# A change to a kernel

A Trainium2 kernel in raw Bass for eight cores. Each change is traced through the code before it is run; then its result is given, and at the end why.

## The inputs

From the reference program:

~~~python
D_MODEL = 2048
BATCH = 1
SEQ = 256
DEPTH = 1
GRID_W = 64
CTX_LEN = 256
CHUNK = 64
EPS = 1e-6
A_HEADS = 16
A_DK = 128
A_DV = 128
A_KW = A_HEADS * A_DK
A_VW = A_HEADS * A_DV
B_HEADS = 4
B_DK = 256
B_DV = 512
B_KW = B_HEADS * B_DK
B_VW = B_HEADS * B_DV
B_RANK = 16
GATE_NORMALIZER = 16.0
IN_COLS = (A_KW, A_VW, A_KW, A_KW, A_VW, B_KW, B_KW, B_VW, B_RANK, B_RANK, B_VW, D_MODEL, D_MODEL)
N_IN = sum(IN_COLS)
kernel_name = 'hgrn2_gla_parallel_prefix_dit_block'
_drawn_inputs = setup_inputs
def setup_inputs(seed: int = 0) -> dict:
    key = jax.random.key(seed)
    ks = jax.random.split(key, 20)
    f32 = jnp.float32
    nrm = lambda k, shape, s: jax.random.normal(k, shape, f32) * s
    return {
        'x': nrm(ks[0], (BATCH, SEQ, D_MODEL), 1.0),
        'c': nrm(ks[1], (BATCH, D_MODEL), 1.0),
        'ctx': nrm(ks[2], (BATCH, CTX_LEN, D_MODEL), 1.0),
        'c_ctx': nrm(ks[3], (D_MODEL,), 1.0),
        'w_ada': nrm(ks[4], (DEPTH, D_MODEL, 3 * D_MODEL), 0.5 * D_MODEL ** -0.5),
        'b_ada': nrm(ks[5], (DEPTH, 3 * D_MODEL), 0.01),
        'norm_g': 1.0 + nrm(ks[6], (DEPTH, D_MODEL), 0.1),
        'w_in': nrm(ks[7], (DEPTH, D_MODEL, N_IN), D_MODEL ** -0.5),
        'hgrn_lb_logits': nrm(ks[8], (DEPTH + 1, 2 * A_KW), 0.5),
        'gla_w_gk': nrm(ks[9], (DEPTH, 2, B_RANK, B_KW), B_RANK ** -0.5),
        'gla_b_gk': nrm(ks[10], (DEPTH, 2, B_KW), 0.1),
        'hgrn_onorm_g': 1.0 + nrm(ks[11], (DEPTH, A_VW), 0.1),
        'gla_onorm_g': 1.0 + nrm(ks[12], (DEPTH, B_VW), 0.1),
        'w_pa': nrm(ks[13], (DEPTH, A_VW, D_MODEL), A_VW ** -0.5),
        'w_pb': nrm(ks[14], (DEPTH, B_VW, D_MODEL), B_VW ** -0.5),
        'w_out': nrm(ks[15], (DEPTH, D_MODEL, D_MODEL), D_MODEL ** -0.5),
        'final_norm_g': 1.0 + nrm(ks[16], (D_MODEL,), 0.1),
    }
def setup_inputs(seed=0):
    import zlib
    import numpy as np
    out = dict(_drawn_inputs(seed))
    spreads = {}
    factors = {'ctx': 2.765,
     'c_ctx': 4.201,
     'b_ada': 7.567,
     'gla_w_gk': 3.548,
     'gla_b_gk': 8.0,
     'hgrn_onorm_g': 5.324,
     'gla_onorm_g': 5.276}
    for name, (base, spread) in spreads.items():
        noise = np.random.default_rng([zlib.crc32(name.encode()), seed]).standard_normal(out[name].shape)
        drawn = base * np.exp(spread * noise) if base else spread * noise
        out[name] = __import__('jax').numpy.asarray(drawn.astype(out[name].dtype))
    for name, factor in factors.items():
        out[name] = (out[name] * factor).astype(out[name].dtype)
    return out
~~~

## The kernel

This version passes the check below. Parts that the changes do not touch are left out, as marked.

~~~python
from contextlib import ExitStack
import numpy as np
import concourse.bass as bass
import concourse.mybir as mybir
from concourse.bass_utils import run_bass_kernel_spmd
F32 = mybir.dt.float32
F32R = mybir.dt.float32r
U32 = mybir.dt.uint32
ALU = mybir.AluOpType
ACT = mybir.ActivationFunctionType
CORES = 8
P = 128
D = 2048
KT = D // P
SEQ = 256
CTX = 256
GRID_W = 64
HALF_W = GRID_W // 2
OWN = SEQ // CORES
MID = 128
EITHER = SEQ - OWN - MID
SLOTS = SEQ + CTX
CTX0 = MID + EITHER
OWN0 = CTX0 + CTX
TILES = SLOTS // P
OWN_P = OWN0 % P
SIDE_BY_SIDE = ((slice(0, CTX0), slice(0, CTX0)), (slice(CTX0, SEQ), slice(OWN0, SLOTS)),
                (slice(SEQ, SLOTS), slice(CTX0, OWN0)))
LATENT_TILES = (0, 1, 3)
LATENTS = SEQ // P
A_HEADS = 16
B_HEADS = 4
B_DK = 256
B_TILES = B_HEADS * B_DK // P
HALF = SEQ // 2
RANK = 16
RPARTS = 3
EPS = 1e-6
GATE_NORMALIZER = 16.0
CH = D // 4
UNIT = 2048
A_LEVELS = OWN.bit_length() - 1
B_LEVELS = HALF.bit_length() - 1
RING = 5
LATE_RING = 8
SPARE = 5
SPARE_SLOT = RING + LATE_RING
SUMS = 4
FF_L = SLOTS - MID
NB = B_TILES * HALF
GROUPS = (("mod0", 16), ("mod1", 16), ("bq", 8), ("aq", 16), ("bg", 16), ("gate", 16), ("mb", 16), ("ag", 16),
          ("ma", 16), ("bv", 16), ("pb", 16), ("ai", 16), ("pa", 16), ("out", 16))
M_BANK = dict(zip([name for name, _ in GROUPS], (0, 1, 0, 1, 0, 1, 0, 1, 0, 1, 1, 0, 1, 0)))
M_BEFORE = {name: [M_BANK[n] for n, _ in GROUPS[:i]].count(M_BANK[name]) for i, (name, _) in enumerate(GROUPS)}
M_UNITS = [(name, kt) for name, n in GROUPS for kt in range(n)]
_MA, _PB = M_UNITS.index(("ma", 0)), M_UNITS.index(("pb", 0))
M_UNITS[_MA:_PB] = M_UNITS[_MA:_MA + KT // 2] + M_UNITS[_MA + KT:_PB] + M_UNITS[_MA + KT // 2:_MA + KT]
FIRST_UNIT = {name: M_UNITS.index((name, 0)) for name, _ in GROUPS}
LAST_UNIT = {name: M_UNITS.index((name, n - 1)) for name, n in GROUPS}
M_HEAD = FIRST_UNIT["aq"]
K_STEPS = B_TILES + 2 * A_HEADS
OUT_STEP = 3
LEV_STEP = OUT_STEP + B_TILES
UNPERM_STEP = LEV_STEP + B_LEVELS + 2
G_STEP = UNPERM_STEP + 1
G_PER_STEP = 3
G_STEPS = -(-KT // G_PER_STEP)
def units_in(k):
    return 4 if G_STEP <= k < G_STEP + G_STEPS else 3
STEP_UNITS, _u = [], M_HEAD
for _k in range(K_STEPS):
    STEP_UNITS.append(list(range(_u, _u + units_in(_k))))
    _u += len(STEP_UNITS[-1])
REST_UNITS = list(range(_u, len(M_UNITS)))
LEFT = FIRST_UNIT["ai"] - _u
LEFT_PER_LEVEL = -(-LEFT // (A_LEVELS + 1))
KEY_HALVES = B_TILES // 2
HALVES_AT = [KT + i for i in (4, 7, 10, 12, 14, 16, 18, 19)]
KEYS_COME = [KT + i for i in (1, 7, 11, 16)]
STREAM, USED_UP = [], []
# ... lines 81 to 86 left out
for _k in range(K_STEPS):
# ... lines 88 to 93 left out
    elif _k >= B_TILES:
        USED_UP.append((None, ("K", _k)))
    for _u in STEP_UNITS[_k]:
        STREAM.append(("M", _u))
        if _u == STEP_UNITS[-1][1]:
            USED_UP.append((RING, ("L", KT // 4 - 1)))
        USED_UP.append((None, ("M", _u)))
# ... lines 101 to 105 left out
PARTS_EARLY = sum(u < 2 * KT for u in HALVES_AT)
AT = {what: n for n, what in enumerate(STREAM)}
def places():
    def m_units(name):
        return [("M", FIRST_UNIT[name] + i) for i in range(KT)]
# ... lines 111 to 130 left out
PLACES = places()
def end_step(name):
    return [LAST_UNIT[name] in units for units in STEP_UNITS].index(True)
def splits(k):
    if k <= B_TILES:
        return [B_TILES + 1 + k] if k else []
    return [2 * k, 2 * k + 1] if k < K_STEPS else []
EARLY = 12
EARLY_STEP = B_TILES + 2 * EARLY + 1
BATCHES = ((0, EARLY), (EARLY, A_HEADS))
def side_steps(k):
    todo = []
    if k == 0:
        todo += [("bqT",), ("rankT",)]
    if k == 1:
        todo.append(("rankP",))
    if 2 <= k < B_TILES + 2:
        todo += [("pm", k - 2), ("z", k - 2)]
    if 1 <= k <= B_TILES:
        todo.append(("tp", k - 1))
    if OUT_STEP + 2 <= k <= LEV_STEP and (k - OUT_STEP) % 2 == 0:
        todo.append(("outT", (k - OUT_STEP) // 2 - 1))
    if OUT_STEP <= k < LEV_STEP:
        todo.append(("out", k - OUT_STEP))
    if LEV_STEP <= k <= LEV_STEP + B_LEVELS:
        todo.append(("lev", k - LEV_STEP))
    if k == UNPERM_STEP - 1:
        todo.append(("ownT",))
    if k == UNPERM_STEP:
        todo.append(("unperm",))
    if G_STEP <= k < G_STEP + G_STEPS:
        todo += [("g", i) for i in range(G_PER_STEP * (k - G_STEP), min(KT + 1, G_PER_STEP * (k - G_STEP + 1)))]
    if EARLY_STEP <= k <= EARLY_STEP + A_LEVELS:
        todo.append(("alev", 0, k - EARLY_STEP))
    if k == end_step("aq") + 2:
        todo.append(("aqT",))
    if k == end_step("bv") + 2:
        todo.append(("obT",))
    if k >= B_TILES + 2 and k % 2 == 0:
        todo.append(("score", (k - B_TILES - 2) // 2))
    if k >= B_TILES + 3 and k % 2:
        todo.append(("scT", (k - B_TILES - 3) // 2))
    return todo
LAST_STEPS = [("score", A_HEADS - 1), ("scT", A_HEADS - 1)] + [("alev", 1, i) for i in range(A_LEVELS + 1)] + \
             [("ga", kt) for kt in range(KT + 1)] + [("oaT",), ("yT",), ("fold",)]
ALL_STEPS = [[("modT", 0), ("modT", 1)]] + [side_steps(k) for k in range(K_STEPS)] + [LAST_STEPS]
SHARED = {"pm": slice(0, SEQ), "outT": slice(SEQ, SEQ + P), "out": slice(SEQ + P, SEQ + 2 * P)}
SIGNALS = {[t for t in todo if t[0] in SHARED][-1] for todo in ALL_STEPS if any(t[0] in SHARED for t in todo)}
def bank_uses():
    uses, count = {}, dict.fromkeys("tbgakl", 0)
    def add(key, bank):
        uses[key] = (bank, count[bank])
        count[bank] += 1
    for todo in ALL_STEPS:
        shared = [t for t in todo if t[0] in SHARED]
        for step in todo:
# ... lines 187 to 211 left out
USE = bank_uses()
QUERIES = [("bqT",), ("aqT",)]
def strided(ap, offset, dims):
    return bass.AP(tensor=ap.tensor, offset=ap.offset + offset, ap=[list(ap.ap[0])] + [list(d) for d in dims])
class Carve:
    def __init__(self, tensor):
        self.tensor, self.at = tensor, 0
    def take(self, n, rows=P):
        self.at += n
        assert self.at <= self.tensor.shape[1], (self.at, self.tensor.shape)
        return self.tensor[0:rows, self.at - n:self.at]
def build_program():
    nc = bass.Bass("TRN2", target_bir_lowering=False)
    def dram(name, shape, dt=F32, kind="ExternalInput"):
        return nc.dram_tensor(name, list(shape), dt, kind=kind).ap()
# ... lines 227 to 246 left out
    B_GATE, B_GAIN, A_GAIN, X_OWN, FINAL = range(5)
    with ExitStack() as stack:
        def sb(name, shape, dt=F32, on=stack):
            return on.enter_context(nc.sbuf_tensor(name, list(shape), dt))
        def sem(name):
            return stack.enter_context(nc.semaphore(name))
        banks = [stack.enter_context(nc.psum_tensor(f"bank{i}", [P, CH], F32)) for i in range(8)]
# ... lines 254 to 388 left out
        def arrived(eng, what):
            slot, before, _ = PLACES[AT[what]]
            eng.wait_ge(raw_here[slot], 16 * (before + 1))
            return raw[slot]
        def bank_free(pe, key):
            bank, before = USE[key]
            if before:
                pe.wait_ge(bank_read[bank], before)
            return ps[bank]
        def bank_filled(eng, key):
            bank, before = USE[key]
            eng.wait_ge(bank_done[bank], before + 1)
            return ps[bank]
        def after_read(eng, key):
            bank, before = USE[key]
            eng.wait_ge(bank_read[bank], before + 1)
        def done_of(key):
            return bank_done[USE[key][0]]
        def read_of(key):
            return bank_read[USE[key][0]]
        def group_filled(eng, name):
            eng.wait_ge(m_used, LAST_UNIT[name] + 1)
            return ps_m[M_BANK[name]]
        def group_read(name):
            return m_read[M_BANK[name]]
        def queries_here(eng, name):
            eng.wait_ge(m_read[M_BANK[name]], M_BEFORE[name] + 1)
        def low_of(eng, t):
            return eng.tensor_tensor(sc_lo[:, t, :], sc_a[:, t, :], sc_hi[t].bitcast(F32), ALU.subtract)
        def ones(n):
            return strided(one_col, 0, [[0, n]])
        def pair_dims(s, n, offset=0):
            return [[s + offset, 2], [2 * s, n], [1, s]]
        SUM_LEVEL, LOW_LEVEL = 2, 4
# ... lines 423 to 448 left out
        CONSTS, LATE_CONSTS = 4, 6
# ... lines 450 to 454 left out
            def own_hidden(part):
                at = slice(part * KT // 2, (part + 1) * KT // 2)
                pool.wait_ge(h32_done, (part + 1) * KT // 2)
                pool.tensor_copy(h_own[:, at, :], xT[:, at, OWN0:SLOTS]).then_inc(own_done, 1)
# ... lines 459 to 496 left out
        def _(pe):
            def group_unit(u):
                name, kt = M_UNITS[u]
                bank = ps_m[M_BANK[name]]
                if kt == 0:
                    if M_BEFORE[name]:
                        pe.wait_ge(m_read[M_BANK[name]], M_BEFORE[name])
                    if name in ("mod0", "mod1", "gate"):
                        pe.wait_ge(c_act_done, 1)
                    elif name == "bv":
                        for k in (KT - 2, KT - 1):
                            after_read(pe, ("gM", k))
                    elif name in ("pb", "pa", "out"):
                        after_read(pe, ({"pb": "obT", "pa": "oaT", "out": "yT"}[name],))
                    elif name == "bq":
                        pe.wait_ge(own_done, 1)
                    elif name != "ai":
                        pe.wait_ge(own_done, 2)
                elif name == "bq" and kt == KT // 4:
                    pe.wait_ge(own_done, 2)
                w = arrived(pe, ("M", u))
                if name == "ai":
                    after_read(pe, ("gaM", kt))
                    for i in range(4):
                        for j in range(4):
                            head = 4 * j + i
                            mm = pe.matmul(bank[j * OWN:(j + 1) * OWN, i * P:(i + 1) * P],
                                           g_a[kt % SUMS][:, head * OWN:(head + 1) * OWN], w[:, head * P:(head + 1) * P],
                                           start=kt == 0 and i == 0, stop=kt == KT - 1, skip_group_check=True)
                elif name == "bq":
                    for part in range(2):
                        k = 2 * kt + part
                        at = part * (UNIT // 2)
                        for j in range(4):
                            mm = pe.matmul(bank[j * OWN:(j + 1) * OWN, 0:B_DK], h_own[:, k, :],
                                           w[:, at + j * B_DK:at + (j + 1) * B_DK], start=k == 0, stop=k == KT - 1)
                else:
                    for j in range(4):
                        if name in ("mod0", "mod1"):
                            lhs = c32[:, kt, :]
                        elif name == "gate":
                            lhs = strided(cc_act, kt, [[0, OWN]])
                        elif name == "bv":
                            lhs = g_b[:, kt, j * OWN:(j + 1) * OWN]
                        elif name in ("pb", "pa", "out"):
                            at = (kt % 4) * P + (kt // 4) * OWN
                            lhs = o_t[:, at:at + OWN]
                        else:
                            lhs = h_own[:, kt, :]
                        mm = pe.matmul(bank[j * OWN:(j + 1) * OWN, :], lhs, w[:, j * CH:(j + 1) * CH],
                                       start=kt == 0, stop=kt == KT - 1)
                mm.then_inc(m_used, 1)
# ... lines 549 to 567 left out
            def hidden_turned(kind, kt):
                key = (kind + "T", kt)
                pe.wait_ge(sum_ready if kind == "g" else tail_sum, kt + 1)
                bank = bank_free(pe, key)
                h_sum = h_sum_b[kt % G_PER_STEP] if kind == "g" else h_sum_a[:, kt, :]
                for t in range(TILES):
                    mm = pe.transpose(bank[:, t * P:(t + 1) * P], h_sum[:, t * P:(t + 1) * P], ident[:, :])
                mm.then_inc(done_of(key), 1)
            def weighted_sum(kind, kt):
# ... lines 577 to 582 left out
                mm.then_inc(done_of(key), 1)
            def side(step):
                kind, i = step[0], (step[1] if len(step) > 1 else None)
                if kind in ("bqT", "aqT", "obT", "oaT", "yT"):
# ... lines 587 to 612 left out
                elif kind == "pm":
                    after_read(pe, ("tp", i))
                    bank = bank_free(pe, step)
                    for t in range(LATENTS):
                        mm = pe.matmul(bank[:, SHARED[kind]], ktok[:, t * P:(t + 1) * P], perm[:, t, :], start=t == 0,
                                       stop=t == LATENTS - 1)
                    if step in SIGNALS:
                        mm.then_inc(done_of(step), 1)
                elif kind == "z":
                    if i == 0:
                        pe.wait_ge(gk_split, 1)
                        after_read(pe, ("rankP",))
                    for d in range(2):
                        bank = bank_free(pe, ("z", i, d))
                        pe.matmul(bank[:, :], gk[:, d, i * P:(i + 1) * P], rB[:, :], start=True,
                                  stop=True).then_inc(done_of(("z", i, d)), 1)
                elif kind == "out":
                    pe.wait_ge(ke_ready, i + 1)
                    bank = bank_free(pe, step)
                    for d in range(2):
                        for n in range(4):
                            keys = e_other[:, d, :] if n == 0 else e_ctx[:, d, (n - 1) * P:n * P]
                            mm = pe.matmul(bank[n * OWN:(n + 1) * OWN, SHARED[kind]], qe[:, d, :], keys, start=d == 0,
                                           stop=d == 1)
                    if step in SIGNALS:
                        mm.then_inc(done_of(step), 1)
                elif kind in ("outT", "ownT", "scT"):
                    after_read(pe, {"outT": lambda: ("out", 2 * i + 1), "ownT": lambda: ("lev", B_LEVELS),
                                    "scT": lambda: ("score", i)}[kind]())
                    bank = bank_free(pe, step)
                    src = sc_turn if kind == "scT" else own_turn
                    mm = pe.transpose(bank[:, SHARED.get(kind, slice(0, P))], src[:, :], ident[:, :])
                    if step in SIGNALS or kind != "outT":
                        mm.then_inc(done_of(step), 1)
                elif kind == "lev":
                    pe.wait_ge(lev_ready, i + 1)
                    bank = bank_free(pe, step)
                    q = q_lev_b if i else qB
                    for d in range(2):
                        for head in range(B_HEADS):
                            m = 2 * head + d
                            mm = pe.matmul(bank[head * OWN:(head + 1) * OWN, 0:P], q[:, m * OWN:(m + 1) * OWN],
                                           k_lev_b[:, m * HALF:(m + 1) * HALF], start=d == 0, stop=d == 1)
                    mm.then_inc(done_of(step), 1)
                elif kind == "unperm":
                    pe.wait_ge(perm_back_here, 16)
                    after_read(pe, ("ownT",))
                    bank = bank_free(pe, step)
                    for n in range(3):
                        for half, scores in enumerate((sc_own, sc_other)):
                            mm = pe.matmul(bank[:, n * P:(n + 1) * P], perm_back[:, half, n * P:(n + 1) * P], scores,
                                           start=half == 0, stop=half == 1)
                    mm.then_inc(done_of(step), 1)
                elif kind == "g":
                    if i == 0:
                        after_read(pe, ("unperm",))
                    if i < KT:
                        hidden_turned("g", i)
                    if i:
                        weighted_sum("g", i - 1)
                elif kind == "score":
                    pe.wait_ge(kp_ready, 2 * i + 2)
                    bank = bank_free(pe, step)
                    for d in range(2):
                        for t in range(1 - d, TILES):
                            at = slice((t - 1 + d) * P, (t + d) * P)
                            mm = pe.matmul(bank[t * OWN:(t + 1) * OWN, 0:P], q_dir[:, d, :], ext[d][:, at],
                                           start=d == 0 or t == 0, stop=d == 1)
                    mm.then_inc(done_of(step), 1)
                elif kind == "alev":
                    batch, i = step[1:]
                    pe.wait_ge(alev_ready, batch * (A_LEVELS + 1) + i + 1)
                    bank = bank_free(pe, step)
                    q = q_lev_a[i % 2] if i else qA
                    for head in range(*BATCHES[batch]):
                        at = slice(head * OWN, (head + 1) * OWN)
                        mm = pe.matmul(bank[OWN_P:P, at], k_lev_a[i % 2][:, at], q[:, at], start=True, stop=True)
                    mm.then_inc(done_of(step), 1)
                elif kind == "fold":
                    pe.wait_ge(fold_here, 16)
                    pe.wait_ge(z_sq, 1)
                    bank = bank_free(pe, step)
                    pe.matmul(bank[:, 0:1], fold, z_rstd, start=True, stop=True).then_inc(done_of(step), 1)
            def key_half(n, dst, half, first_slot=0):
                pe.wait_ge(lo_done, n + 1)
                for i in range(KT // 2):
                    kt = half * (KT // 2) + i
                    if n == 0:
                        pe.wait_ge(h_done, kt + 1)
                    hi, lo = w_hi[n % 2][:, i * P:(i + 1) * P], w_lo[n % 2][:, i * P:(i + 1) * P]
                    pe.matmul(dst, hi, h_hi[:, kt, first_slot:SLOTS], start=n < 2 * B_TILES and i == 0 or kt == 0,
                              stop=False)
                    pe.matmul(dst, hi, h_lo[:, kt, first_slot:SLOTS], start=False, stop=False)
                    mm = pe.matmul(dst, lo, h_hi[:, kt, first_slot:SLOTS], start=False,
                                   stop=n < 2 * B_TILES and i == KT // 2 - 1 or kt == KT - 1)
                mm.then_inc(half_used, 1)
            def rank_half(part):
                pe.wait_ge(wr_here, 16)
                pe.wait_ge(h_hi_done, (part + 1) * KT // 2)
                for kt in range(part * KT // 2, (part + 1) * KT // 2):
                    j = kt % 4
                    mm = pe.matmul(ps["a"][j * 2 * RANK:(j + 1) * 2 * RANK, :], wr_raw[:, kt * 2 * RANK:(kt + 1) * 2 * RANK],
                                   xT[:, kt, :], start=kt < 4, stop=kt >= KT - 4)
                mm.then_inc(rank_done, 1)
            XT_AT = 8
            for u in range(HALVES_AT[-1] + 1):
                if u in HALVES_AT:
                    n = HALVES_AT.index(u)
                    if n >= 2:
                        pe.wait_ge(part_done, n - 1)
                    else:
                        pe.wait_ge(xT_read, KT)
                    key_half(n, ps_k[n % 2][:, :], 0)
                    if n == 0:
                        rank_half(0)
                group_unit(u)
                for kt in range(2 * (u - XT_AT), 2 * (u - XT_AT) + 2):
                    if 0 <= kt < KT:
                        if kt == 0:
                            pe.wait_ge(consts, 16 * CONSTS)
                            pe.wait_ge(xn_done, TILES)
                        if kt >= 2:
                            pe.wait_ge(xT_read, kt - 1)
                        for t in range(TILES):
                            mm = pe.transpose(ps_k[kt % 2][:, t * P:(t + 1) * P], xs[:, t, kt * P:(kt + 1) * P],
                                              ident[:, :])
                        mm.then_inc(xT_done, 1)
                if u in (KT, 2 * KT):
                    turn_quarters(("modT", u // KT - 1), u // KT)
            rest = list(range(HALVES_AT[-1] + 1, M_HEAD))
            for u in rest[:2]:
                group_unit(u)
            rank_half(1)
            for u in rest[2:]:
                group_unit(u)
            pe.wait_ge(late_consts, 16 * LATE_CONSTS)
            pe.wait_ge(part_done, B_TILES)
            def decays_of(k):
                for step in side_steps(k):
                    if step[0] == "z":
                        side(step)
            for k in range(K_STEPS):
                bank = ps_k[k % 2]
                first_slot = MID if k >= B_TILES and (k - B_TILES) % 2 == 0 else 0
                dst = bank[:, 0:SLOTS - first_slot]
                if 2 <= k < B_TILES + 2:
                    pe.wait_ge(bk_read, k - 1)
                elif k >= B_TILES + 2:
                    pe.wait_ge(k_read, k - B_TILES - 1)
                if k < B_TILES:
                    key_half(B_TILES + k, dst, 1)
                    for n, u in enumerate(STEP_UNITS[k]):
                        if n == len(STEP_UNITS[k]) - 1:
                            decays_of(k)
                        group_unit(u)
                else:
                    for half in range(2):
                        key_half(2 * k + half, dst, half, first_slot)
                        if half == 0:
                            decays_of(k)
                    for u in STEP_UNITS[k]:
                        group_unit(u)
                for step in side_steps(k):
                    if step[0] != "z":
                        side(step)
            hidden_turned("ga", 0)
            side(("score", A_HEADS - 1))
            side(("scT", A_HEADS - 1))
            for i in range(A_LEVELS + 1):
                if i == 0:
                    pe.wait_ge(k_read, 2 * A_HEADS)
                side(("alev", 1, i))
                for u in REST_UNITS[:LEFT][LEFT_PER_LEVEL * i:LEFT_PER_LEVEL * (i + 1)]:
                    group_unit(u)
                if i == SUM_LEVEL:
                    pe.wait_ge(sc_hi_done, TILES - 1)
                    weighted_parts(0, range(TILES - 1), False)
                    hidden_turned("ga", 1)
            weighted_parts(1, range(TILES - 1), False)
            ai0 = FIRST_UNIT["ai"]
            pe.wait_ge(sc_done, 1)
            pe.wait_ge(sc_low_done, TILES - 1)
            for kt in range(1, KT + 2):
                if 2 <= kt < KT:
                    hidden_turned("ga", kt)
                if kt <= KT:
                    weighted_parts(kt - 1, range(TILES - 1 if kt <= 2 else 0, TILES), True)
                if kt >= 2:
                    group_unit(ai0 + kt - 2)
            side(("oaT",))
            for kt in range(KT):
                group_unit(FIRST_UNIT["pa"] + kt)
            side(("yT",))
            for kt in range(KT):
                group_unit(FIRST_UNIT["out"] + kt)
            side(("fold",))
        @block.scalar
        def _(act):
            act.dma_start(cc, cc_d).then_inc(c_here, 16)
            for t in range(TILES):
                act.dma_start(xs[:, t, :], x_d[t]).then_inc(x_here[t], 16)
            def split_hi(n):
                k, half = divmod(n, 2)
                w = arrived(act, ("K", k))
                if n >= 2:
                    act.wait_ge(half_used, n - 1)
                act.activation(w_hi[half][:, :], w[:, half * (UNIT // 2):(half + 1) * (UNIT // 2)],
                               ACT.Copy).then_inc(hi_done, 1)
            def inverse_root(dst, src, width):
                act.drain()
                act.activation(dst, src, ACT.Ln, bias=eps_col, scale=1.0 / width)
                act.drain()
                act.activation(dst, dst, ACT.Exp, scale=-0.5).then_inc(rstd_done, 1)
            act.wait_ge(c_here, 16)
            act.activation(cc_sig, cc, ACT.Sigmoid).then_inc(c_sig_done, 1)
            act.wait_ge(consts, 16 * CONSTS)
            act.wait_ge(lb_shifted, 1)
            act.activation(lbl, lbl, ACT.Exp).then_inc(lb_exp, 1)
            for t in range(TILES):
                act.wait_ge(x_here[t], 16)
                act.drain()
                act.activation(xT[:, t * 4:t * 4 + 4, :], xs[:, t, :].rearrange("p (k n) -> p k n", n=SLOTS),
                               ACT.Square, accum_out=ssq[:, t:t + 1])
            act.wait_ge(memset_done, 1)
            act.drain()
            act.activation(rstd0, ssq, ACT.Ln, bias=eps_col, scale=1.0 / D)
            act.drain()
            act.activation(rstd0, rstd0, ACT.Exp, scale=-0.5).then_inc(rstd0_done, 1)
            for kt in range(KT):
                act.wait_ge(xT_done, kt + 1)
                act.activation(xT[:, kt, :], ps_k[kt % 2][:, :], ACT.Copy).then_inc(xT_read, 1)
            def hidden_hi(kt):
                act.activation(xT[:, kt, CTX0:OWN0], xT[:, kt, CTX0:OWN0], ACT.Identity,
                               scale=mod[:, 1, 1, kt:kt + 1], bias=mod[:, 0, 1, kt:kt + 1])
                act.wait_ge(h32_done, kt + 1)
                act.drain()
                act.activation(h_hi[:, kt, :], xT[:, kt, :], ACT.Copy).then_inc(h_hi_done, 1)
            def keys_part(n):
                act.wait_ge(half_used, n + 1)
                if n == 0:
                    act.wait_ge(rank_done, 1)
                act.activation(k_part[n], ps_k[n % 2][:, :], ACT.Copy).then_inc(part_done, 1)
            for part in range(2):
                bank = group_filled(act, f"mod{part}")
                act.activation(m_tmp, bank[:, :], ACT.Copy).then_inc(group_read(f"mod{part}"), 1)
                act.drain().then_inc(tmp_ready, 1)
                bank = bank_filled(act, ("modT", part))
                act.activation(ada_cols, bank[:, :], ACT.Copy).then_inc(read_of(("modT", part)), 1)
                act.wait_ge(mod_ready, part + 1)
                k0 = part * KT // 2
                if part == 0:
                    split_hi(0)
                    for kt in range(KT // 2):
                        hidden_hi(kt)
                    act.wait_ge(own_done, 1)
                    act.wait_ge(h_done, KT // 2)
                    for n in range(PARTS_EARLY):
                        split_hi(n + 1)
                        keys_part(n)
                    split_hi(PARTS_EARLY + 1)
                else:
                    for kt in range(k0, KT):
                        hidden_hi(kt)
                        if kt % 2:
                            n = PARTS_EARLY + (kt - k0) // 2
                            if n < B_TILES - 1:
                                keys_part(n)
                            if n + 2 < B_TILES:
                                split_hi(n + 2)
                    keys_part(B_TILES - 1)
            act.wait_ge(late_consts, 16 * LATE_CONSTS)
            split_hi(B_TILES)
            act.wait_ge(rank_done, 2)
            for to, at in SIDE_BY_SIDE:
                mm = act.activation(r_raw[:, to], ps["a"][:, at], ACT.Copy)
            mm.then_inc(rank_read, 1)
            split_hi(B_TILES + 1)
            bank = group_filled(act, "bq")
            act.activation(m_tmp[:, 0:B_DK], bank[:, 0:B_DK], ACT.Copy)
            act.drain().then_inc(tmp_ready, 1)
            act.wait_ge(gk_here, 16 * 2 * RPARTS)
            act.wait_ge(own_done, 2)
            act.activation(gk[:, :, :], gk_raw, ACT.Copy).then_inc(gk_hi_done, 1)
            def keys_in(k):
                act.drain()
                bank = ps_k[k % 2]
                act.wait_ge(half_used, 2 * k + 2)
                i = k - B_TILES
                n = SLOTS if i % 2 else FF_L
                if i >= 2:
                    act.wait_ge(kk_read, i - 1)
                act.activation(kk[i % 2][:, 0:n], bank[:, 0:n], ACT.Sigmoid, scale=-1.0).then_inc(k_read, 1)
                act.drain().then_inc(sig_ready, 1)
            def turned_quarters(key, dst, heads, per, scale=1.0):
                act.drain()
                act.wait_ge(q_turned, QUERIES.index(key) + 1)
                name = key[0][:2]
                bank = ps_m[M_BANK[name]]
                act.activation(strided(dst, 0, [[OWN, per], [per * OWN, 4], [1, OWN]]),
                               strided(bank[:, :], 0, [[P, per], [OWN, 4], [1, OWN]]), ACT.Copy,
                               scale=scale).then_inc(group_read(name), 1)
            def decays(m):
                act.drain()
                for d in range(2):
                    n = 2 * m + d
                    bank = bank_filled(act, ("z", m, d))
                    at = slice(d * B_TILES + m, d * B_TILES + m + 1)
                    if n == 0:
                        act.wait_ge(bgk_neg_done, 1)
                        act.wait_ge(bk_read, 2)
                    act.activation(zab[d], bank[:, :], ACT.Abs, bias=bgk[:, at])
                    if n >= 2:
                        act.wait_ge(f_used, n - 1)
                    act.activation(fB[d], bank[:, :], ACT.Relu, scale=-1.0,
                                   bias=bgk_neg[:, at]).then_inc(read_of(("z", m, d)), 1)
                act.drain()
                for d in range(2):
                    act.activation(zab[d], zab[d], ACT.Exp, scale=-1.0)
                act.drain()
                for d in range(2):
                    act.activation(zab[d], zab[d], ACT.Ln, bias=one_col).then_inc(sp_ready, 1)
            def decays_exp(m, d):
                act.wait_ge(lf_ready, 2 * m + d + 1)
                at = (1 - d) * NB + m * HALF
                act.activation(fOB[:, at:at + HALF], fB[d][:, 0:HALF], ACT.Exp, scale=-1.0 / GATE_NORMALIZER)
                act.activation(fB[d][:, HALF:SEQ], fB[d][:, HALF:SEQ], ACT.Exp, scale=sel[:, 2 + d:3 + d])
                act.activation(fB[d][:, SEQ:SLOTS], fB[d][:, SEQ:SLOTS], ACT.Exp,
                               scale=-1.0 / GATE_NORMALIZER).then_inc(f_ready, 1)
            def side(step):
                act.drain()
                kind, i = step[0], (step[1] if len(step) > 1 else None)
                if kind == "bqT":
                    turned_quarters(step, qB, B_HEADS, 2, float(B_DK) ** -0.5)
                elif kind == "aqT":
                    turned_quarters(step, qA, A_HEADS, 4)
                elif kind in ("obT", "oaT", "yT"):
                    bank = bank_filled(act, step)
                    act.activation(o_t, bank[:, :], ACT.Copy).then_inc(read_of(step), 1)
                elif kind == "rankT":
                    bank = bank_filled(act, step)
                    act.activation(strided(r_tok, 0, [[RPARTS * 2 * RANK, TILES], [2 * RANK, RPARTS], [1, 2 * RANK]]),
                                   strided(bank[:, :], 0, [[2 * RANK, TILES], [0, RPARTS], [1, 2 * RANK]]),
                                   ACT.Copy).then_inc(read_of(step), 1)
                elif kind == "tp":
                    bank = bank_filled(act, step)
                    if i:
                        bank_filled(act, ("pm", i - 1))
                    act.activation(ktok, bank[:, 0:SEQ], ACT.Copy).then_inc(read_of(step), 1)
                elif kind == "z":
                    decays(i)
                    decays_exp(i, 0)
                    decays_exp(i, 1)
                elif kind == "g" and i < KT:
                    hidden("g", i)
                elif kind == "score":
                    bank = bank_filled(act, step)
                    act.activation(sc_turn[:, :], bank[:, 0:P], ACT.Copy).then_inc(read_of(step), 1)
                elif kind == "scT":
                    bank = bank_filled(act, step)
                    act.activation(sc_a[:, :, i * OWN:(i + 1) * OWN],
                                   bank[:, 0:TILES * OWN].rearrange("p (t n) -> p t n", t=TILES),
                                   ACT.Copy).then_inc(read_of(step), 1)
            def hidden(kind, kt):
                act.drain()
                key = (kind + "T", kt)
                bank = bank_filled(act, key)
                if kt >= 2:
                    bank_filled(act, (kind + "M", kt - 2))
                act.activation(hT[kt % 2], bank[:, :], ACT.Copy).then_inc(read_of(key), 1)
            def group_out(name):
                act.drain()
                if name == "aq":
                    bank = group_filled(act, name)
                    act.activation(m_tmp, bank[:, :], ACT.Copy)
                    act.drain().then_inc(tmp_ready, 1)
                elif name in ("bg", "ag"):
                    bank = group_filled(act, name)
                    if name == "ag":
                        act.wait_ge(row_used, 2)
                    act.activation(bg_s if name == "bg" else ag_s, bank[:, :], ACT.Sigmoid).then_inc(gate_sig, 1)
                elif name in ("mb", "ma"):
                    bank = group_filled(act, name)
                    act.activation(mb_s if name == "mb" else ma_s, bank[:, :], ACT.Sigmoid).then_inc(group_read(name), 1)
                elif name == "bv":
                    bank = group_filled(act, name)
                    act.wait_ge(gain_used, 1)
                    act.activation(o_t, bank[:, :], ACT.Square, accum_out=b_rstd)
                    inverse_root(b_rstd, b_rstd, CH)
                elif name == "ai":
                    bank = group_filled(act, name)
                    for i in range(4):
                        act.activation(o_t[:, i * P:(i + 1) * P], bank[:, i * P:(i + 1) * P], ACT.Square,
                                       accum_out=a_rstd[:, i:i + 1])
                    inverse_root(a_rstd, a_rstd, P)
            ends = {end_step(name): name for name in ("aq", "bg", "gate", "mb", "ag", "bv", "ma")}
            for k in range(K_STEPS + 1):
                for n in splits(k):
                    split_hi(n)
                if k > B_TILES:
                    keys_in(k - 1)
                if k - 1 in ends:
                    group_out(ends[k - 1])
                for step in (side_steps(k - 1) if k else []):
                    side(step)
            def turned_in(kt):
                bank = bank_filled(act, ("gaT", kt))
                if kt >= 2:
                    bank_filled(act, ("gaM", kt - 2))
                act.activation(w_hi[kt % 2][:, 0:SLOTS], bank[:, :], ACT.Copy).then_inc(turned_hi, 1)
            act.wait_ge(half_used, 2 * K_STEPS)
            turned_in(0)
            side(("score", A_HEADS - 1))
            side(("scT", A_HEADS - 1))
            act.drain()
            for t in range(TILES - 1):
                act.activation(sc_hi[t], sc_a[:, t, :], ACT.Copy).then_inc(sc_hi_done, 1)
            for kt in range(1, KT):
                turned_in(kt)
                if kt == 1:
                    act.wait_ge(sc_ready, 1)
                    act.activation(sc_hi[TILES - 1], sc_a[:, TILES - 1, :], ACT.Copy).then_inc(sc_hi_done, 1)
            group_out("ai")
            side(("oaT",))
            side(("yT",))
            act.wait_ge(z_ready, 1)
            act.activation(o_t, m_tmp, ACT.Square, accum_out=z_rstd)
            act.drain().then_inc(z_sq, 1)
            bank = bank_filled(act, ("fold",))
            inverse_root(z_rstd, bank[:, 0:1], D)
        @block.vector
        def _(dve):
            def split_lo(n):
                k, half = divmod(n, 2)
                slot = PLACES[AT[("K", k)]][0]
                dve.wait_ge(hi_done, n + 1)
                dve.tensor_tensor(w_lo[half][:, :], raw[slot][:, half * (UNIT // 2):(half + 1) * (UNIT // 2)],
                                  w_hi[half][:, :].bitcast(F32), ALU.subtract).then_inc(lo_done, 1)
            dve.memset(one_col, 1.0)
            dve.memset(c32, 0.0)
            dve.memset(eps_col, EPS).then_inc(memset_done, 1)
            dve.wait_ge(c_sig_done, 1)
            dve.tensor_tensor(cc_act, cc, cc_sig, ALU.mult)
            dve.drain()
            dve.tensor_copy(c32[:, :, 0:2].rearrange("p k c -> p c k"),
                            cc_act.rearrange("p (c k) -> p c k", c=2)).then_inc(c_act_done, 1)
            n = 2 * A_HEADS
            dve.wait_ge(consts, 16 * CONSTS)
            dve.tensor_tensor(lb_max, lbl[:, 0:n], lbl[:, n:2 * n], ALU.max)
            dve.drain()
            dve.tensor_tensor(lbl.rearrange("p (r n) -> p r n", r=2), lbl.rearrange("p (r n) -> p r n", r=2),
                              strided(lb_max, 0, [[0, 2], [1, n]]), ALU.subtract).then_inc(lb_shifted, 1)
            dve.wait_ge(lb_exp, 1)
            dve.tensor_tensor(lb_sum, lbl[:, 0:n], lbl[:, n:2 * n], ALU.add)
            dve.drain()
            dve.reciprocal(lb_sum, lb_sum)
            dve.drain()
            dve.tensor_tensor(lb_max, lbl[:, 0:n], lb_sum, ALU.mult)
            dve.drain()
            dve.tensor_scalar(oml, lb_max, -1.0, 1.0, ALU.mult, ALU.add)
            dve.wait_ge(rstd0_done, 1)
            for t in range(TILES):
                dve.tensor_scalar(xs[:, t, :], xs[:, t, :], rstd0[:, t:t + 1], None, ALU.mult).then_inc(xn_done, 1)
            def h_low(kt):
                dve.wait_ge(h_hi_done, kt + 1)
                dve.tensor_tensor(h_lo[:, kt, :], xT[:, kt, :], h_hi[:, kt, :].bitcast(F32),
                                  ALU.subtract).then_inc(h_done, 1)
            for part in range(2):
                k0 = part * KT // 2
                turned = [[4, 2], [1, 4]]
                after_read(dve, ("modT", part))
                for w in range(2):
                    for s in range(2):
                        dve.tensor_tensor(strided(mod[:, w, s, k0:], 0, turned),
                                          strided(ada_cols, 2 * w * OWN + s, [[OWN, 2], [P, 4]]),
                                          strided(b_col, w * KT + k0, turned), ALU.add)
                dve.drain()
                for s in range(2):
                    at = mod[:, 1, s, k0:k0 + KT // 2]
                    mm = dve.scalar_tensor_tensor(at, at, 1.0, g_col[:, k0:k0 + KT // 2], ALU.add, ALU.mult)
                mm.then_inc(mod_ready, 1)
                dve.drain()
                dve.wait_ge(xT_read, KT)
                if part == 0:
                    split_lo(0)
                for kt in range(k0, k0 + KT // 2):
                    for at in (slice(0, CTX0), slice(OWN0, SLOTS)):
                        mm = dve.tensor_scalar(xT[:, kt, at], xT[:, kt, at], mod[:, 1, 0, kt:kt + 1],
                                               mod[:, 0, 0, kt:kt + 1], ALU.mult, ALU.add)
                    mm.then_inc(h32_done, 1)
                    if kt > k0:
                        h_low(kt - 1)
                    n = PARTS_EARLY + (kt - k0) // 2
                    if part and kt % 2 and n + 2 < B_TILES:
                        split_lo(n + 2)
                h_low(k0 + KT // 2 - 1)
                if part == 0:
                    for n in range(PARTS_EARLY + 1):
                        split_lo(n + 1)
            dve.wait_ge(late_consts, 16 * LATE_CONSTS)
            split_lo(B_TILES)
            split_lo(B_TILES + 1)
            dve.tensor_scalar(bgk_neg, bgk, -1.0, None, ALU.mult).then_inc(bgk_neg_done, 1)
            dve.wait_ge(own_done, 2)
            dve.wait_ge(rank_done, 2)
            dve.memset(ext[0][:, FF_L - OWN:FF_L], 0.0)
            dve.memset(ext[1][:, OWN0:SLOTS], 0.0)
            dve.memset(e_ctx[:, :, 0:EITHER], 0.0)
            dve.memset(e_ctx[:, :, EITHER + CTX:FF_L], 0.0)
            dve.wait_ge(gk_hi_done, 1)
            low = slice(2 * RANK, 4 * RANK)
            dve.tensor_tensor(gk[low], gk_raw[low], gk[low].bitcast(F32), ALU.subtract).then_inc(gk_split, 1)
            def keys_in(k):
                dve.drain()
                dve.wait_ge(half_used, B_TILES + k + 1)
                for to, at in SIDE_BY_SIDE:
                    mm = dve.tensor_tensor(kraw[k % 3][:, to], ps_k[k % 2][:, at], k_part[k][:, at], ALU.add)
                mm.then_inc(bk_read, 1)
            def rank_in():
                dve.drain()
                bank = bank_filled(dve, ("rankP",))
                dve.tensor_copy(rB[:, :], bank[0:RPARTS * 2 * RANK, :])
                dve.drain()
                low = rB[4 * RANK:6 * RANK, :]
                dve.tensor_tensor(low, bank[4 * RANK:6 * RANK, :], low.bitcast(F32),
                                  ALU.subtract).then_inc(read_of(("rankP",)), 1)
            def keys_b(m):
                dve.drain()
                bank = bank_filled(dve, ("pm", m))
                dve.tensor_copy(kOB[:, m * HALF:(m + 1) * HALF], bank[:, 0:HALF])
                last = dve.tensor_copy(k_other, bank[:, HALF:SEQ])
                if ("pm", m) in SIGNALS:
                    last.then_inc(read_of(("pm", m)), 1)
            def outside_b(m, d):
                dve.drain()
                n = 2 * m + d
                dve.wait_ge(f_ready, n + 1)
                if d == 0 and m:
                    bank_filled(dve, ("out", m - 1))
                own = fOB[:, (1 - d) * NB + m * HALF:(1 - d) * NB + (m + 1) * HALF]
                other, ctx = fB[d][:, HALF:SEQ], fB[d][:, SEQ:SLOTS]
                eo, ec = e_other[:, d, :], e_ctx[:, d, EITHER:EITHER + CTX]
                if d == 0:
                    dve.memset(eo[:, HALF - 1:HALF], 1.0)
                    dve.tensor_tensor_scan(c_own, own, ones(HALF), 1.0, ALU.mult, ALU.mult)
                    dve.tensor_tensor_scan(eo[:, HALF - 2::-1], other[:, HALF - 1:0:-1], ones(HALF - 1), 1.0, ALU.mult,
                                           ALU.mult)
                    dve.drain()
                    edge = ec[:, CTX - 1:CTX]
                    dve.tensor_tensor(edge, eo[:, 0:1], other[:, 0:1], ALU.mult)
                else:
                    dve.memset(eo[:, 0:1], 1.0)
                    dve.tensor_tensor_scan(c_own[:, ::-1], own[:, ::-1], ones(HALF), 1.0, ALU.mult, ALU.mult)
                    dve.tensor_tensor_scan(eo[:, 1:HALF], other[:, 0:HALF - 1], ones(HALF - 1), 1.0, ALU.mult, ALU.mult)
                    dve.drain()
                    edge = ec[:, 0:1]
                    dve.tensor_tensor(edge, eo[:, HALF - 1:HALF], other[:, HALF - 1:HALF], ALU.mult)
                dve.tensor_tensor(q_own, c_own, row_sel[:, :], ALU.mult)
                dve.drain()
                if d == 0:
                    dve.tensor_tensor_scan(ec[:, CTX - 2::-1], ctx[:, CTX - 1:0:-1], ones(CTX - 1), edge, ALU.mult,
                                           ALU.mult).then_inc(f_used, 1)
                else:
                    dve.tensor_tensor_scan(ec[:, 1:CTX], ctx[:, 0:CTX - 1], ones(CTX - 1), edge, ALU.mult,
                                           ALU.mult).then_inc(f_used, 1)
# ... lines 1177 to 1248 left out
            def own_turned():
                dve.drain()
                bank = bank_filled(dve, ("ownT",))
                dve.tensor_copy(sc_own, bank[:, 0:P]).then_inc(read_of(("ownT",)), 1)
# ... lines 1253 to 1259 left out
            def sum_in(kind, kt):
                dve.drain()
                key = (kind + "M", kt)
                bank = bank_filled(dve, key)
                dve.tensor_copy(g_b[:, kt, :], bank[:, 0:P]).then_inc(read_of(key), 1)
# ... lines 1265 to 1360 left out
            def hidden_sum(kt):
                if kt >= G_PER_STEP:
                    bank_filled(dve, ("gT", kt - G_PER_STEP))
                dve.tensor_tensor(h_sum_b[kt % G_PER_STEP], h_hi[:, kt, :].bitcast(F32), h_lo[:, kt, :].bitcast(F32),
                                  ALU.add).then_inc(sum_ready, 1)
            def gain_in(gate, rows):
                dve.wait_ge(rows_here[rows], 16)
                dve.drain()
                dve.tensor_tensor(gate, gate, row_b, ALU.mult)
                dve.drain().then_inc(row_used, 1)
            def group_out(name):
                dve.drain()
                bank = ps_m[M_BANK[name]]
                if name in ("bg", "ag"):
                    gate = bg_s if name == "bg" else ag_s
                    dve.wait_ge(gate_sig, 1 if name == "bg" else 2)
                    dve.tensor_tensor(gate, gate, bank[:, :], ALU.mult).then_inc(group_read(name), 1)
                    if name == "ag":
                        dve.wait_ge(rows_here[1], 16)
                        dve.drain()
                        dve.tensor_tensor(ag_s, ag_s, row_a, ALU.mult).then_inc(gain_used, 1)
                elif name == "gate":
                    group_filled(dve, name)
                    dve.wait_ge(bias_here, 16)
                    dve.tensor_tensor(gate_s, bank[:, :], row_b, ALU.add).then_inc(group_read(name), 1)
                    dve.drain().then_inc(row_used, 1)
                elif name == "mb":
                    gain_in(bg_s, 0)
                elif name == "bv":
                    dve.wait_ge(rstd_done, 1)
                    dve.scalar_tensor_tensor(m_tmp, bank[:, :], b_rstd, bg_s, ALU.mult,
                                             ALU.mult).then_inc(group_read(name), 1)
                    dve.drain().then_inc(tmp_ready, 1)
                    dve.drain().then_inc(row_used, 1)
                elif name == "pb":
                    group_filled(dve, name)
                    dve.tensor_tensor(y_acc, bank[:, :], mb_s, ALU.mult).then_inc(group_read(name), 1)
                elif name == "ai":
                    dve.wait_ge(rstd_done, 2)
                    for i in range(4):
                        at = slice(i * P, (i + 1) * P)
                        mm = dve.scalar_tensor_tensor(m_tmp[:, at], bank[:, at], a_rstd[:, i:i + 1], ag_s[:, at],
                                                      ALU.mult, ALU.mult)
                    mm.then_inc(group_read(name), 1)
                    dve.drain().then_inc(tmp_ready, 1)
                    dve.drain().then_inc(row_used, 1)
                elif name == "pa":
                    group_filled(dve, name)
                    dve.tensor_tensor(m_tmp, bank[:, :], ma_s, ALU.mult).then_inc(group_read(name), 1)
                    dve.drain()
                    dve.tensor_tensor(m_tmp, m_tmp, y_acc, ALU.add).then_inc(tmp_ready, 1)
                elif name == "out":
                    group_filled(dve, name)
                    dve.tensor_tensor(m_tmp, bank[:, :], gate_s, ALU.mult).then_inc(group_read(name), 1)
                    dve.wait_ge(rows_here[2], 16)
                    dve.wait_ge(rows_here[3], 16)
                    dve.drain()
                    dve.tensor_tensor(m_tmp, m_tmp, x_own, ALU.add).then_inc(z_ready, 1)
                    dve.wait_ge(rstd_done, 3)
                    for half in range(2):
                        at = slice(half * (CH // 2), (half + 1) * (CH // 2))
                        dve.scalar_tensor_tensor(m_tmp[:, at], m_tmp[:, at], z_rstd, fin_row[:, at], ALU.mult,
                                                 ALU.mult).then_inc(out_ready, 1)
            ends = {end_step(name): name for name in ("aq", "bg", "gate", "mb", "ag", "bv", "ma")}
            for k in range(K_STEPS + 1):
                before = side_steps(k - 1) if k else []
                for n in splits(k):
                    split_lo(n)
# ... lines 1429 to 1456 left out
                for step in before:
                    if step[0] == "z":
                        outside_b(step[1], 0)
                        outside_b(step[1], 1)
                for step in side_steps(k) if k < K_STEPS else []:
                    if step[0] == "g" and step[1] < KT:
                        hidden_sum(step[1])
# ... lines 1464 to 1504 left out
_PROGRAM = {}
def program():
    if "nc" not in _PROGRAM:
        _PROGRAM["nc"] = build_program()
    return _PROGRAM["nc"]
def slots_of(core):
    start = OWN * (core + 1)
    order = [(start + n) % SEQ for n in range(SEQ - OWN)]
    return order, [OWN * core + n for n in range(OWN)]
def core_constants(core):
# ... lines 1515 to 1534 left out
    lm_b = np.stack([(pair_b >= 1 << lv) & (pair_b < 2 << lv) for lv in range(B_LEVELS)], 1).astype(np.uint32)
    side = np.array([half, 1 - half, -half / GATE_NORMALIZER, (half - 1) / GATE_NORMALIZER], np.float32)
    sel = np.ascontiguousarray(np.broadcast_to(side, (P, 4)))
    row_sel = np.ascontiguousarray(np.broadcast_to((j % 4 == row).astype(np.float32), (P, P)))
    return {"perm": perm, "perm_back": back, "mask_either": mask, "level_masks_a": np.ascontiguousarray(lm_a),
            "level_masks_b": np.ascontiguousarray(lm_b), "core_cols": sel, "row_sel": row_sel}
def by_rows(w):
    return w.reshape(KT, P, -1)
def column_tiles(w):
    return np.ascontiguousarray(w.reshape(KT, P, -1, P).transpose(2, 1, 0, 3)).reshape(-1, P, UNIT)
# ... lines 1545 to 1563 left out
    def columns(v, n):
        return np.ascontiguousarray(v.reshape(n, P).T)
    def quarters(v):
        return np.ascontiguousarray(np.repeat(v.reshape(4, 1, CH), OWN, axis=1)).reshape(P, CH)
# ... lines 1568 to 1616 left out
~~~

## The check

Each version is built for the chip and then run in the instruction-level simulator with its race detector on. The run must end, and the outputs must be finite and agree with the reference within bounds. A version can fail by a data race, a semaphore race, a deadlock, NaN or inf, wrong values, a read of memory that it has not written, or a refusal by the build. The simulator fills memory that was never written with NaN and refuses most reads of bytes that still belong to an earlier tile. The race detector takes semaphore waits and drains, with what follows from them, as order. Queue order serves between TensorE's matmuls and transposes, except in the row-tile case below; on another engine it does not order a compute instruction's write after an earlier compute instruction's read, whatever the distance. It also counts as data races, when nothing orders them, two engines on one PSUM bank and 32-partition quadrant, reads included; two matmuls from different row tiles of one tiling mode into one bank and quadrant; and two Pool instructions in which different Q7 cores both read or both write the same 16 partitions, the cores being counted from each operand's start partition. A wait on an engine's compute instruction covers its earlier compute instructions. Most reads of SBUF or PSUM bytes last written under another tensor's name are refused, padding included.

## Change 1, to the kernel above

~~~diff
--- before.py
+++ after.py
@@ -770,11 +770,12 @@
                         key_half(2 * k + half, dst, half, first_slot)
                         if half == 0:
                             decays_of(k)
-                    for u in STEP_UNITS[k]:
-                        group_unit(u)
                 for step in side_steps(k):
                     if step[0] != "z":
                         side(step)
+                if k >= B_TILES:
+                    for u in STEP_UNITS[k]:
+                        group_unit(u)
             hidden_turned("ga", 0)
             side(("score", A_HEADS - 1))
             side(("scT", A_HEADS - 1))
~~~

### Trace

1. The diff has one hunk, in the TensorE loop over `K_STEPS`. For `k >= B_TILES` the call `for u in STEP_UNITS[k]: group_unit(u)` moves from before the non-z `side(step)` calls to after them. It touches raw slots, `ps_m` banks 0 and 1, `m_used`, and the order of those against the side banks. No increment or wait is added or lost. Steps 0 to 7 keep their order.

2. Numbers. `B_TILES` = 8 and `K_STEPS` = 40. `LEV_STEP` = 3+8 = 11, `B_LEVELS` = 7, `UNPERM_STEP` = 20, `G_STEP` = 21, `G_STEPS` = 6, so the g steps are 21 to 26 and take four units each. `M_HEAD` = 16+16+8 = 40. Step k ≤ 21 starts at unit 40+3k: step 8 holds 64-66, step 10 holds 70-72, step 15 holds 85-87, step 21 holds 103-106. Groups: aq 40-55, bg 56-71, gate 72-87, mb 88-103, ag 104-119. Hence bg ends in step 10, gate in 15 and mb in 21.

3. Does step 8 stall? Its sides include `("pm", 6)`, which waits for the read of `("tp", 6)`. That transpose is in PE step 7, and ScalarE reads it in its iteration 8 through `side_steps(k - 1)`. The iteration first runs `split_hi(16)`, `split_hi(17)` and `keys_in` only for k > 8. No group ends in step 7 (61-63). Nothing there needs units 64-66.

4. Does step 10, where bg ends, stall? The sides are `("out", 7)` and `("score", 0)`. Score waits `kp_ready` 2, which needs key tiles 8 and 9. ScalarE reads tile 9 in iteration 10 with `keys_in(9)`, on `half_used` 20, reached in PE step 9. ScalarE's `group_out("bg")` comes in iteration 11. No printed line ties this side to unit 71; VectorE's iteration body is partly left out.

5. Can a moved unit lose a data order? `m_used` is attached to the unit's own last matmul, and the group readers use `group_filled` or, for some of VectorE's, wait for ScalarE's work behind it. The aqT turn is in step 5+2 = 7, before the moved region. For bv, `after_read(pe, ("gM", k))` still stands in front of its first unit. Later units only get later, so these uses close on those waits.

6. Step 21 has `("g", 0)`, `("g", 1)`, `("g", 2)` and `("scT", 5)`. Does any of them need something ScalarE gives only after unit 103? For i = 1 the PE runs `hidden_turned("g", 1)` and then `weighted_sum("g", 0)`, inside the same PE step 21. The weighted sum consumes the turned hidden state copied out by `act.activation(hT[kt % 2], bank[:, :], ACT.Copy).then_inc(read_of(key), 1)`. The first lines of `weighted_sum` are left out. That copy is however the printed consumer of bank gT, and its increment is the only signal of `hT[0]`, so a sum of hidden tile 0 must be held for it.

7. When does ScalarE make that copy? `hidden("g", 0)` is called from `side(step)` over `side_steps(k - 1)`, that is in ScalarE iteration 22. In that iteration the order is `split_hi(44)` and `split_hi(45)`, `keys_in(21)`, then `if k - 1 in ends: group_out(ends[k - 1])`, then the sides. `split_hi(45)` waits `half_used` 44, and `keys_in(21)` also waits 44; the PE gave both with `key_half(43)` in step 21, before the sides.

8. `ends` contains `end_step("mb")` = 21, so iteration 22 runs `group_out("mb")`, whose first line is `group_filled(act, name)`: `m_used` ≥ 103+1 = 104. After step 20 the PE has issued units 0 to 102, so `m_used` is 103. Unit 103 is the first in `STEP_UNITS[21]`, and the new code issues it only after all sides of step 21.

9. The cycle: PE in `weighted_sum("g", 0)` needs the ScalarE copy of gT 0. ScalarE stands in `group_out("mb")` before that copy and needs unit 103. Unit 103 stands behind the PE's wait in its own program order. Formerly unit 103 preceded the sides, which fed the wait. Can another engine raise `m_used`? The only printed increment is `mm.then_inc(m_used, 1)` in `group_unit`, so nothing does.

10. Later places: ag ends with unit 119, the first of step 25 (119-122), where g 12 to 14 run. ScalarE iteration 26 runs `group_out("ag")` before `hidden("g", 12)`, the same cycle again. It is never reached.

11. Weighing: no race is seen earlier in the printed lines, and the stop at step 21 depends on program order rather than timing. The unseen part is the exact wait line in `weighted_sum`; without any such wait the passing code would race on `hT`. The forecast is a deadlock between TensorE and ScalarE.

Verdict before the run: it deadlocks (chance of passing: 3 in 100).

### Result

The version deadlocked.

~~~text
DeadlockException: Deadlock detected!
simulate(): machine quiescent with 5 timeline(s) still parked — deadlock:
  Core 0: ACT waits for PE, PE waits for ACT.
  Core 0: ACT is stuck at I-5999 (EventSemaphore, just before kernel.py:996): m_used (Sem151) is 103 and must be >= 104. PE I-2870 (Matmult, kernel.py:546) would add 1, but comes 30 instructions after I-2840, where PE is stuck; 112 more instructions would add to it.
  Core 0: PE is stuck at I-2840 (EventSemaphore, just before kernel.py:574): bank_read_t (Sem179) is 12 and must be >= 13. ACT I-6004 (Activation, kernel.py:982) would add 1, but comes 5 instructions after I-5999, where ACT is stuck; 34 more instructions would add to it.
  Core 0: SP is stuck at I-301 (EventSemaphore, just before kernel.py:443): m_used (Sem151) is 103 and must be >= 104. PE I-2870 (Matmult, kernel.py:546) would add 1, but comes 30 instructions after I-2840, where PE is stuck; 112 more instructions would add to it.
  Core 0: DVE is stuck at I-7386 (EventSemaphore, just before kernel.py:1265): bank_done_g (Sem175) is 8 and must be >= 9. PE I-2850 (Matmult, kernel.py:581) would add 1, but comes 10 instructions after I-2840, where PE is stuck; 15 more instructions would add to it.
  Core 0: PL is stuck at I-628 (EventSemaphore, just before kernel.py:495): row_used (Sem197) is 1 and must be >= 2. DVE I-7417 (Drain, just before kernel.py:1049) would add 1, but comes 31 instructions after I-7386, where DVE is stuck; 2 more instructions would add to it.
~~~

## Trying a fix

Step 9 found the cycle: ACT's `group_out("mb")` needs `m_used` 104, reads 103. The printed PE wait, `bank_read_t` 12 against 13, is `bank_free` in `hidden_turned("g", 1)`, before `weighted_sum`. Repair: group-ending units before the sides, which mends step 10's ag case too; the others stay moved.

~~~diff
--- before.py
+++ after.py
@@ -771,9 +771,13 @@
                         if half == 0:
                             decays_of(k)
+                    units = STEP_UNITS[k]
+                    early = max([0] + [units.index(u) + 1 for u in LAST_UNIT.values() if u in units])
+                    for u in units[:early]:
+                        group_unit(u)
                 for step in side_steps(k):
                     if step[0] != "z":
                         side(step)
                 if k >= B_TILES:
-                    for u in STEP_UNITS[k]:
+                    for u in units[early:]:
                         group_unit(u)
             hidden_turned("ga", 0)
~~~

Unit 103 now precedes the sides of step 21 and unit 119 those of step 25, so ScalarE passes `group_out` and reaches the copies of bank gT. Steps 10, 15, 32 and 35 get the same order. Unit and key order in the stream is unchanged, and no increment is added. The remaining risk is a left-out wait in VectorE or SP that needs a deferred unit in steps 22 to 39, or a race that the stop hid. Chance of passing: 87 in 100.

The patched version passed the check.

The run confirms that the stop is gone and that the patched version meets no other fault in the check; it was not run on a chip. The patch cures the cycle and keeps the change elsewhere. It orders more than needed in steps 10 and 15, which the failing version had passed: step 15 is back in its old order, and units 70 and 71 lead in step 10. Not all other units stay moved, as the try says: units ahead of a group's last one in its step, such as 142 in step 32, also go before the sides. The parts for steps 25, 32 and 35 were not tested alone.

## Why change 1 failed

The rule, from the code and the message: a wait placed ahead of an instruction on its queue holds that instruction. TensorE and ScalarE each kept such a wait ahead of what the other needed. Formerly unit 103 was issued before the sides, which protected the same ScalarE order.

A chip would hang as well: the semaphore waits are unsatisfiable by program order, a cause of hangs that the Trainium skill lists under debugging hangs (not run).

The trace in hindsight. Both counts, 103 and 104, were reached in step 8 and the cycle in step 9; these decided the case. Step 3 puts `split_hi(16)` in ScalarE's iteration 8, but `splits(8)` gives 17 alone, and 16 comes in iteration 7; its conclusion stands. Step 9 misplaces TensorE's stop: "PE in `weighted_sum("g", 0)` needs the ScalarE copy". TensorE never got that far. Step 6 rested on left-out lines of `weighted_sum`; the printed `bank_free` and the ScalarE copy already supplied a wait, though the bank assignment is left out. Step 8 says "whose first line is `group_filled(act, name)`"; the first is `act.drain()`. Step 10's second cycle at unit 119 recounts correctly; the patched version lacks it, since that unit now precedes the sides of step 25. The failing run does not show the unseen wait of step 11, since TensorE stopped before `weighted_sum("g", 0)`; the deadlock does not depend on it.

To carry over. When work on one queue is moved behind steps that wait for another engine, check the other engine's program order: if it waits for the moved work before giving what those steps need, both stop. Test the steps where a group ends, and include the wait for a free PSUM bank.
